# A change to a kernel

A Trainium2 kernel in Tile. Each change is traced through the code before it is run; then its result is given, and at the end why.

## The inputs

From the reference program:

~~~python
D_MODEL = 2048
BATCH = 1
SEQ = 256
DEPTH = 1
MIX_WIDTH = D_MODEL
ATTN_WIDTH = MIX_WIDTH // 2
CONV_WIDTH = MIX_WIDTH - ATTN_WIDTH
HEAD_DIM = 128
N_HEADS = ATTN_WIDTH // HEAD_DIM
CONV_GROUP = 128
N_CONV_GROUPS = CONV_WIDTH // CONV_GROUP
CONV_K = 3
IN_WIDTH = 3 * ATTN_WIDTH + 3 * CONV_WIDTH
MOBA_BLOCK = 256
MOBA_TOPK = 3
Q_CHUNK = 32
D_FF = 5632
FFN_CONV_K = 3
EPS = 1e-6
NEG_INF = -1e30
kernel_name = "hybrid_moba_shortconv_convffn_block"
_drawn_inputs = setup_inputs
def setup_inputs(seed: int = 0) -> dict:
    key = jax.random.key(seed)
    ks = jax.random.split(key, 20)
    f32 = jnp.float32
    nrm = lambda k, shape, s: jax.random.normal(k, shape, f32) * s
    gain = lambda k, shape: 1.0 + 0.02 * jax.random.normal(k, shape, f32)
    return {
        "x": jax.random.normal(ks[0], (BATCH, SEQ, D_MODEL), f32),
        "c": jax.random.normal(ks[1], (BATCH, D_MODEL), f32),
        "w_ada": nrm(ks[2], (DEPTH, D_MODEL, 6 * D_MODEL), 0.5 * D_MODEL ** -0.5),
        "b_ada": nrm(ks[3], (DEPTH, 6 * D_MODEL), 0.02),
        "norm1_g": gain(ks[4], (DEPTH, D_MODEL)),
        "w_in": nrm(ks[5], (DEPTH, D_MODEL, IN_WIDTH), D_MODEL ** -0.5),
        "q_norm_g": gain(ks[6], (DEPTH, HEAD_DIM)),
        "k_norm_g": gain(ks[7], (DEPTH, HEAD_DIM)),
        "conv_w": nrm(ks[8], (DEPTH, CONV_K, CONV_WIDTH), CONV_K ** -0.5),
        "conv_b": nrm(ks[9], (DEPTH, CONV_WIDTH), 0.02),
        "attn_out_g": gain(ks[10], (DEPTH, ATTN_WIDTH)),
        "conv_out_g": gain(ks[11], (DEPTH, CONV_WIDTH)),
        "w_out": nrm(ks[12], (DEPTH, MIX_WIDTH, D_MODEL), MIX_WIDTH ** -0.5),
        "norm2_g": gain(ks[13], (DEPTH, D_MODEL)),
        "w_ffn_up": nrm(ks[14], (DEPTH, D_MODEL, 2 * D_FF), D_MODEL ** -0.5),
        "ffn_conv_w": nrm(ks[15], (DEPTH, FFN_CONV_K, 2 * D_FF), FFN_CONV_K ** -0.5),
        "ffn_conv_b": nrm(ks[16], (DEPTH, 2 * D_FF), 0.02),
        "w_ffn_down": nrm(ks[17], (DEPTH, D_FF, D_MODEL), D_FF ** -0.5),
    }
def setup_inputs(seed=0):
    import zlib
    import numpy as np
    out = dict(_drawn_inputs(seed))
    spreads = {}
    factors = {'norm1_g': 7.366,
     'q_norm_g': 8.0,
     'k_norm_g': 8.0,
     'conv_b': 8.0,
     'attn_out_g': 8.0,
     'conv_out_g': 8.0,
     'norm2_g': 8.0,
     'ffn_conv_b': 8.0}
    for name, (base, spread) in spreads.items():
        noise = np.random.default_rng([zlib.crc32(name.encode()), seed]).standard_normal(out[name].shape)
        drawn = base * np.exp(spread * noise) if base else spread * noise
        out[name] = __import__('jax').numpy.asarray(drawn.astype(out[name].dtype))
    for name, factor in factors.items():
        out[name] = (out[name] * factor).astype(out[name].dtype)
    return out
~~~

## The kernel

This version passes the check below.

~~~python
from contextlib import ExitStack
import concourse.bass as bass
import concourse.tile as tile
from concourse import mybir
from concourse.masks import make_identity
from concourse._compat import with_exitstack
F32 = mybir.dt.float32
F32R = mybir.dt.float32r
AF = mybir.ActivationFunctionType
ALU = mybir.AluOpType
AX = mybir.AxisListType
P = 128
D = 2048
S = 256
NK = D // P
ATT = 1024
HD = 128
NH = 8
DFF = 5632
EPS = 1e-6
SCALE = HD ** -0.5
NEG = -1e30
SH1, SC1, G1, SH2, SC2, G2 = range(6)
@with_exitstack
def tile_block(
    ctx: ExitStack,
    tc: tile.TileContext,
    x, c, w_ada, b_ada, norm1_g, w_in, q_norm_g, k_norm_g, conv_w, conv_b,
    attn_out_g, conv_out_g, w_out, norm2_g, w_up, fcw, fcb, w_down, out,
):
    nc = tc.nc
    mm = nc.tensor.matmul
    act = nc.scalar.activation
    V = nc.vector
    const = ctx.enter_context(tc.tile_pool(name="const", bufs=1))
    sb = ctx.enter_context(tc.tile_pool(name="sb", bufs=1))
    ps = ctx.enter_context(tc.tile_pool(name="ps", bufs=1, space=bass.MemoryType.PSUM))
    ctx.enter_context(tc.manual_schedule())
    def bank(name):
        return ps.tile([P, 512], F32, tag="b", bufs=8, name=name)
    def t2k(name, dt=F32):
        return sb.tile([P, 512], dt, tag="t2k", bufs=N_T2K, name=name)
    def t1k(name, dt=F32):
        return sb.tile([P, 256], dt, tag="t1k", bufs=N_T1K, name=name)
    def small(n, name):
        return sb.tile([P, n], F32, tag="small", bufs=16, name=name, padded_shape=[P, 32])
    N_T2K, N_T1K, N_RAW, N_HL = 52, 8, 4, 3
    def rows(name, srcs):
        n = sum(r for _, r in srcs)
        t = const.tile([n, P], F32, name=name)
        at = 0
        for src, r in srcs:
            nc.scalar.dma_start(t[at:at + r, :], src.rearrange("(r p) -> r p", p=P))
            at += r
        return t, n
    vc, _ = rows("vc", [(c[0], 16)])
    ident = const.tile([P, P], F32, name="ident")
    make_identity(nc, ident)
    ones = const.tile([P, P], F32, name="ones")
    nc.vector.memset(ones, 1.0)
    c32 = const.tile([P, P], F32, name="c32")
    nc.vector.memset(c32, 1.0 / 32.0)
    mask = const.tile([P, 384], F32, name="mask")
    nc.gpsimd.memset(mask, 0.0)
    for a in (0, 256):
        nc.gpsimd.affine_select(out=mask[:, a:a + 128], in_=mask[:, a:a + 128],
                                compare_op=ALU.is_ge, fill=NEG, base=0,
                                pattern=[[-1, 128]], channel_multiplier=1)
    def to_cols(v, n, name):
        p = bank("pv_" + name)
        nc.tensor.transpose(p[:, :n], v[:n, :], ident[:n, :n])
        t = const.tile([P, n], F32, name=name)
        V.tensor_copy(t, p[:, :n])
        return t
    def rsqrt_a(ss, n, scale):
        m, t = small(n, "rsm"), small(n, "rst")
        V.tensor_scalar(m, ss, scale, EPS, op0=ALU.mult, op1=ALU.add)
        act(t, m, AF.Sqrt)
        return m, t
    def rsqrt_b(r, m, t):
        V.reciprocal(out=r, in_=t)
        V.scalar_tensor_tensor(out=t, in0=r, scalar=-0.5, in1=r, op0=ALU.mult, op1=ALU.mult)
        V.tensor_tensor(out=t, in0=t, in1=m, op=ALU.mult)
        V.scalar_tensor_tensor(out=r, in0=t, scalar=1.5, in1=r, op0=ALU.add, op1=ALU.mult)
    def rsqrt(r, ss, n, scale):
        rsqrt_b(r, *rsqrt_a(ss, n, scale))
    pending, ready = [], []
    def want(issue):
        pending.append(issue)
    def load_next():
        if pending:
            t = sb.tile([P, 4, 512], F32, tag="raw", bufs=N_RAW, name="raw")
            pending.pop(0)(t)
            ready.append(t)
    def take():
        t = ready.pop(0)
        return t
    def w_load(w, k0, nk, cols):
        def issue(t):
            if len(cols) == 1:
                a, n = cols[0]
                nc.sync.dma_start(
                    t[:, :nk, :n], w[0, k0 * P:(k0 + nk) * P, a:a + n].rearrange("(k p) f -> p k f", p=P))
            else:
                at = 0
                for a, n in cols:
                    nc.sync.dma_start(
                        t[:, :nk, at:at + n],
                        w[0, k0 * P:(k0 + nk) * P, a:a + n].rearrange("(k p) f -> p k f", p=P))
                    at += n
        return issue
    splits, halfway = [], []
    def split_hi(nk):
        t = take()
        hi = sb.tile([P, 4, 512], F32R, tag="hi", bufs=N_HL, name="hi")
        act(hi[:, :nk], t[:, :nk], AF.Copy)
        halfway.append((t, hi, nk))
    def split_lo():
        t, hi, nk = halfway.pop(0)
        lo = sb.tile([P, 4, 512], F32R, tag="lo", bufs=N_HL, name="lo")
        V.tensor_tensor(out=lo[:, :nk], in0=t[:, :nk], in1=hi[:, :nk].bitcast(F32), op=ALU.subtract)
        splits.append((hi, lo))
        load_next()
    csil = const.tile([P, NK], F32, name="csil")
    crep = const.tile([P, NK, 32], F32, name="crep")
    A1 = const.tile([P, NK], F32, name="A1")
    B1 = const.tile([P, NK], F32, name="B1")
    A2 = const.tile([P, NK], F32, name="A2")
    B2 = const.tile([P, NK], F32, name="B2")
    class Ada:
        def __init__(self, part, c0, pe, n=512):
            self.part, self.c0, self.pe, self.n = part, c0, pe, n
            self.rows = 2048 // n
            self.tiles = NK // self.rows
            self.nch = n // P
            self.acc = None
        def want(self, r):
            a = self.part * D + self.c0 * P
            k0 = r * self.rows
            def issue(t):
                nc.sync.dma_start(self.view(t), w_ada[0, k0 * P:(k0 + self.rows) * P, a:a + self.n]
                                  .rearrange("(k p) f -> p k f", p=P))
            return issue
        def view(self, t):
            return t.rearrange("p a b -> p (a b)").rearrange("p (k f) -> p k f", f=self.n)
        def consume(self, r):
            t = self.view(take())
            if self.pe:
                if r == 0:
                    self.acc = bank(f"ada{self.part}_{self.c0}")[:, :self.n]
                for j in range(self.rows):
                    q = 32 * (j % 4)
                    mm(self.acc[q:q + 32, :], crep[:, self.rows * r + j, :], t[:, j, :],
                       start=(r == 0 and j < 4), stop=(r == self.tiles - 1 and j >= self.rows - 4),
                       tile_position=(0, q))
            else:
                if r == 0:
                    self.acc = t2k(f"ada{self.part}_{self.c0}")[:, :self.n]
                for j in range(self.rows):
                    i = self.rows * r + j
                    if i == 0:
                        V.tensor_scalar(self.acc, t[:, j, :], csil[:, i:i + 1], None, op0=ALU.mult)
                    else:
                        V.scalar_tensor_tensor(out=self.acc, in0=t[:, j, :], scalar=csil[:, i:i + 1],
                                               in1=self.acc, op0=ALU.mult, op1=ALU.add)
            load_next()
        def evac(self):
            if self.pe:
                ev = t2k(f"adae{self.part}_{self.c0}")[:, :self.n]
                act(ev, self.acc, AF.Copy)
                self.acc = ev
            if self.part in (G1, G2):
                self.bias = t2k(f"gb{self.part}_{self.c0}")
                a = self.part * D + self.c0 * P
                nc.sync.dma_start(self.bias, b_ada[0:1, a:a + self.n].to_broadcast([P, self.n]))
        def cols(self):
            m = self.nch
            p = bank(f"adac{self.part}_{self.c0}")
            for k in range(m):
                nc.tensor.transpose(p[:, k * P:(k + 1) * P], self.acc[:, k * P:(k + 1) * P], ident)
            z = small(4, "adaz")[:, :m]
            if self.pe:
                V.tensor_reduce(out=z, in_=p[:, :self.n].rearrange("p (k j r) -> p k j r", j=4, r=32)[:, :, :, 0],
                                axis=AX.X, op=ALU.add)
            else:
                for k in range(m):
                    act(self.acc[:, k * P:(k + 1) * P], p[:, k * P:(k + 1) * P], AF.Copy,
                        accum_out=z[:, k:k + 1])
            b = bcol[:, self.part * NK + self.c0:self.part * NK + self.c0 + m]
            s = slice(self.c0, self.c0 + m)
            if self.part in (SH1, SH2):
                V.tensor_tensor(out=(B1 if self.part == SH1 else B2)[:, s], in0=z, in1=b, op=ALU.add)
            else:
                A, g = (A1, g1n) if self.part == SC1 else (A2, g2n)
                V.scalar_tensor_tensor(out=z, in0=z, scalar=1.0, in1=b, op0=ALU.add, op1=ALU.add)
                V.tensor_tensor(out=A[:, s], in0=z, in1=g[:, s], op=ALU.mult)
        def spread(self):
            p = bank(f"adab{self.part}_{self.c0}")
            mm(p, c32 if self.pe else ones, self.acc, start=True, stop=True)
            V.tensor_tensor(out=self.bias, in0=p, in1=self.bias, op=ALU.add)
            gB[self.part, self.c0 // 4] = self.bias
    gB = {}
    slots, tasks, extra = [], {}, {}
    def at(i, f, *a):
        tasks.setdefault(i, []).append((f, a))
    hT = {}
    pacc = {}
    mainp = {}
    QK = ["q0", "k0", "v0", "q1", "k1", "v1"]
    CV = ["c0", "x0", "g0", "c1", "x1", "g1"]
    COL = {"q0": 0, "q1": 1, "k0": 2, "k1": 3, "v0": 4, "v1": 5, "g0": 6, "g1": 7, "c0": 8, "c1": 9,
           "x0": 10, "x1": 11}
    ORDER = QK + CV
    SLICES = [(0, 4), (4, 10), (10, 16)]
    def halves(v):
        return v[:, :256], v[:, 256:]
    def mm_tok(key, hi, lo, kts, nk, first, last, by_t=False):
        if first:
            mainp[key] = [bank(f"m{key}{t}") for t in range(2)]
        order = [(k, t) for t in range(2) for k in range(nk)] if by_t else [(k, t) for k in range(nk) for t in range(2)]
        for k, t in order:
            o = mainp[key][t]
            a, b = (v[:, t * P:(t + 1) * P] for v in kts[k])
            mm(o, a, hi[:, k], start=(first and k == 0), stop=False)
            mm(o, a, lo[:, k], start=False, stop=False)
            mm(o, b, hi[:, k], start=False, stop=(last and k == nk - 1))
    def evac_in(f, si):
        for t in range(2):
            p = mainp[f, si][t]
            if si == 0:
                pacc[f, t] = t2k(f"pa_{f}{t}")
                act(pacc[f, t], p, AF.Copy)
            else:
                V.tensor_tensor(out=pacc[f, t], in0=p, in1=pacc[f, t], op=ALU.add)
    in_last = {}
    for si, (ka, kb) in enumerate(SLICES):
        for f in ORDER:
            n = 4 if kb - ka == 4 else 3
            for k in range(ka, kb, n):
                first, last = k == ka, k + n == kb
                def go(hi, lo, f=f, si=si, k=k, n=n, first=first, last=last):
                    mm_tok((f, si), hi, lo, [halves(hT[k + j]) for j in range(n)], n, first, last)
                slots.append((w_load(w_in, k, n, [(COL[f] * 512, 512)]), n, go))
            at(len(slots), evac_in, f, si)
            if si == 2:
                in_last[f] = len(slots)
    N_IN = len(slots)
    mixT = {}
    x1, x1T = {}, {}
    ss2 = const.tile([P, 4, 2], F32, name="ss2")
    rAC = {}
    def load_x():
        for t in range(2):
            for f in range(4):
                x1[t, f] = t2k(f"x1_{t}{f}")
                nc.sync.dma_start(x1[t, f], x[0, t * P:(t + 1) * P, f * 512:(f + 1) * 512])
    def evac_a(f):
        for t in range(2):
            y = t2k(f"y{f}{t}")
            V.scalar_tensor_tensor(out=y, in0=mainp["A", f][t], scalar=rAC["A"][:, t:t + 1], in1=gB[G1, f],
                                   op0=ALU.mult, op1=ALU.mult)
            V.tensor_tensor(out=x1[t, f], in0=y, in1=x1[t, f], op=ALU.add)
    def evac_c(f):
        for t in range(2):
            y = t2k(f"z{f}{t}")
            V.scalar_tensor_tensor(out=y, in0=mainp["C", f][t], scalar=rAC["C"][:, t:t + 1], in1=gB[G1, f],
                                   op0=ALU.mult, op1=ALU.mult)
            V.tensor_tensor(out=x1[t, f], in0=y, in1=x1[t, f], op=ALU.add)
    def evac_out(f):
        ys = [t2k(f"y{f}{t}") for t in range(2)]
        for t in range(2):
            act(ys[t], mainp["A", f][t], AF.Copy, scale=rAC["A"][:, t:t + 1])
        for t in range(2):
            y = ys[t]
            V.scalar_tensor_tensor(out=y, in0=mainp["C", f][t], scalar=rAC["C"][:, t:t + 1], in1=y,
                                   op0=ALU.mult, op1=ALU.add)
            V.tensor_tensor(out=y, in0=y, in1=gB[G1, f], op=ALU.mult)
            V.tensor_tensor(out=x1[t, f], in0=y, in1=x1[t, f], op=ALU.add)
    def sq_out(f):
        for t in range(2):
            act(t2k("x1s"), x1[t, f], AF.Square, accum_out=ss2[:, f, t:t + 1])
    def tr_out(f):
        for h in range(2):
            p = bank(f"x1t{f}{h}")
            for k in range(2):
                for t in range(2):
                    nc.tensor.transpose(p[:, k * 256 + t * P:k * 256 + (t + 1) * P],
                                        x1[t, f][:, (2 * h + k) * P:(2 * h + k + 1) * P], ident)
            x1T[f * 2 + h] = t2k(f"x1T{f}{h}")
            act(x1T[f * 2 + h], p, AF.Copy)
    def ss_part():
        V.tensor_reduce(out=ss2[:, 3], in_=ss2[:, :3].rearrange("p f t -> p t f"), axis=AX.X, op=ALU.add)
        V.tensor_scalar(ss2[:, 3], ss2[:, 3], 1.0 / D, EPS, op0=ALU.mult, op1=ALU.add)
        act(small(2, "pre"), ss2[:, 3], AF.Sqrt)
    seq = [(g, part, k) for part, k0 in (("A", 0), ("C", 8)) for k in (k0, k0 + 4) for g in (0, 1)]
    seq += [(g, part, k) for g in (2, 3) for part, k0 in (("A", 0), ("C", 8)) for k in (k0, k0 + 4)]
    for n, (f, part, k) in enumerate(seq):
        def go(hi, lo, part=part, f=f, k=k, tf=n == len(seq) - 1):
            mm_tok((part, f), hi, lo, [halves(mixT[k + j]) for j in range(4)], 4, k % 8 == 0, k % 8 == 4, tf)
        slots.append((w_load(w_out, k, 4, [(f * 512, 512)]), 4, go))
        i = len(slots)
        if f < 3 and k == 12:
            at(i, evac_out, f)
            at(i + 1, sq_out, f)
            at(i + 2, tr_out, f)
        elif f == 3 and k == 4:
            at(i, evac_a, f)
            at(i, ss_part)
    N_OUT = len(slots)
    h2T, gT, zp = {}, {}, {}
    rB = const.tile([P, 256], F32, name="rB")
    def norm2():
        m, q, r = small(2, "n2m"), small(2, "n2q"), small(2, "n2r")
        for t in range(2):
            act(t2k("x1s"), x1[t, 3], AF.Square, accum_out=q[:, t:t + 1])
        V.scalar_tensor_tensor(out=m, in0=q, scalar=1.0 / D, in1=ss2[:, 3], op0=ALU.mult, op1=ALU.add)
        act(q, m, AF.Sqrt)
        rsqrt_b(r, m, q)
        d = t1k("n2d")
        for t in range(2):
            V.tensor_scalar(d[:, t * P:(t + 1) * P], ident, r[:, t:t + 1], None, op0=ALU.mult)
        p = bank("n2b")
        mm(p[:, :256], ones, d, start=True, stop=True)
        V.tensor_copy(rB, p[:, :256])
    def h2_chunks(ks):
        ts = {}
        for n in range(len(ks) + 1):
            if n < len(ks):
                k = ks[n]
                xt = x1T[k // 2][:, (k % 2) * 256:(k % 2) * 256 + 256]
                t = ts[k] = t1k("h2f")
                V.scalar_tensor_tensor(out=t, in0=xt, scalar=A2[:, k:k + 1], in1=rB, op0=ALU.mult, op1=ALU.mult)
                h2T[k] = t2k(f"h2_{k}", F32R)
                act(h2T[k][:, :256], t, AF.Identity, bias=B2[:, k:k + 1])
            if n:
                k = ks[n - 1]
                V.scalar_tensor_tensor(out=h2T[k][:, 256:], in0=ts[k], scalar=B2[:, k:k + 1],
                                       in1=h2T[k][:, :256].bitcast(F32), op0=ALU.add, op1=ALU.subtract)
    at(N_OUT, evac_c, 3)
    at(N_OUT, norm2)
    at(N_OUT, h2_chunks, range(8))
    at(N_OUT + 1, tr_out, 3)
    ub, uy = {}, {}
    def up_sum(grp):
        new = grp not in ub
        c = [t2k(f"ub{grp}") for _ in range(2)]
        for ft in range(4):
            act(c[ft // 2][:, (ft % 2) * 256:(ft % 2) * 256 + 256], zp[grp][ft][:, 256:], AF.Copy)
        for ft in range(4):
            d = c[ft // 2][:, (ft % 2) * 256:(ft % 2) * 256 + 256]
            V.tensor_tensor(out=d, in0=zp[grp][ft][:, :256], in1=d, op=ALU.add)
        if new:
            ub[grp] = c
        else:
            for a, b in zip(ub[grp], c):
                V.tensor_tensor(out=a, in0=a, in1=b, op=ALU.add)
        del zp[grp]
    def up_conv(grp):
        uy[grp] = [t2k(f"uy{grp}") for _ in range(2)]
        for w in range(2):
            for j in range(2):
                i = w * 44 + 2 * grp + j
                b, y = (v[w][:, j * 256:(j + 1) * 256] for v in (ub[grp], uy[grp]))
                act(y, b, AF.Identity, bias=fcols[3][:, i:i + 1], scale=fcols[2][:, i:i + 1])
        for w in range(2):
            for j in range(2):
                i = w * 44 + 2 * grp + j
                b, y = (v[w][:, j * 256:(j + 1) * 256] for v in (ub[grp], uy[grp]))
                V.scalar_tensor_tensor(out=y[:, 1:], in0=b[:, :255], scalar=fcols[1][:, i:i + 1], in1=y[:, 1:],
                                       op0=ALU.mult, op1=ALU.add)
                V.scalar_tensor_tensor(out=y[:, 2:], in0=b[:, :254], scalar=fcols[0][:, i:i + 1], in1=y[:, 2:],
                                       op0=ALU.mult, op1=ALU.add)
        del ub[grp]
        act(uy[grp][0], uy[grp][0], AF.Silu)
    def up_gate(grp):
        g, u = uy.pop(grp)
        V.tensor_tensor(out=g, in0=g, in1=u, op=ALU.mult)
        hi, lo = t2k(f"gh{grp}", F32R), t2k(f"gl{grp}", F32R)
        act(hi, g, AF.Copy)
        V.tensor_tensor(out=lo, in0=g, in1=hi.bitcast(F32), op=ALU.subtract)
        for j in range(2):
            gT[2 * grp + j] = (hi[:, j * 256:(j + 1) * 256], lo[:, j * 256:(j + 1) * 256])
    dacc = {}
    def evac_down(seg, f):
        for t in range(2):
            p = mainp["D", seg, f][t]
            if seg == 0:
                dacc[t, f] = t2k(f"da{t}{f}")
                act(dacc[t, f], p, AF.Copy)
            elif seg < len(SEGS) - 1:
                V.tensor_tensor(out=dacc[t, f], in0=p, in1=dacc[t, f], op=ALU.add)
            else:
                y = t2k(f"d{f}{t}")
                V.tensor_tensor(out=y, in0=p, in1=gB[G2, f], op=ALU.mult)
                V.tensor_tensor(out=y, in0=y, in1=x1[t, f], op=ALU.add)
                nc.sync.dma_start(out[0, t * P:(t + 1) * P, f * 512:(f + 1) * 512], y)
    def gate_down(f):
        for t in range(2):
            V.tensor_tensor(out=dacc[t, f], in0=dacc[t, f], in1=gB[G2, f], op=ALU.mult)
            V.tensor_tensor(out=x1[t, f], in0=dacc[t, f], in1=x1[t, f], op=ALU.add)
    SEGS = [(0, 8), (8, 13), (13, 18), (18, 22)]
    for seg, (ga, gb_) in enumerate(SEGS):
        for ks in ([(0, 8), (8, 16)] if seg == 0 else [(0, 16)]):
            if ks == (8, 16):
                UP_2 = len(slots)
            for grp in range(ga, gb_):
                for k in range(ks[0], ks[1], 4):
                    def go(hi, lo, grp=grp, k=k, ks=ks):
                        if k == ks[0]:
                            zp[grp] = [bank(f"z{grp}_{ft}") for ft in range(4)]
                        for j in range(4):
                            xt = h2T[k + j]
                            first, last = k + j == ks[0], k + j == ks[1] - 1
                            for ft in range(4):
                                o = zp[grp][ft]
                                wh, wl = hi[:, j, ft * P:(ft + 1) * P], lo[:, j, ft * P:(ft + 1) * P]
                                if last:
                                    mm(o[:, :256], wl, xt[:, :256], start=False, stop=False)
                                mm(o, wh, xt, start=first, stop=last)
                                if not last:
                                    mm(o[:, :256], wl, xt[:, :256], start=False, stop=False)
                    slots.append((w_load(w_up, k, 4, [(grp * 256, 256), (DFF + grp * 256, 256)]), 4, go))
                at(len(slots), up_sum, grp)
                if ks[1] == 16:
                    d = grp // 2 if seg == 0 else 0
                    at(len(slots) + 1 + d, up_conv, grp)
                    at(len(slots) + 2 + d, up_gate, grp)
        ka, kb = 2 * ga, 2 * gb_
        if seg == len(SEGS) - 1:
            for f in range(4):
                at(len(slots) - 8 + 2 * f, gate_down, f)
        if seg == 1:
            UP_3 = len(slots)
        cuts = {16: (4, 4, 4, 4), 10: (4, 3, 3), 8: (3, 3, 2)}[kb - ka]
        parts = []
        for f in range(0, 4, 2):
            k = ka
            for n in cuts:
                parts += [(f, k, n), (f + 1, k, n)]
                k += n
        for f, k, n in parts:
            def go(hi, lo, seg=seg, f=f, k=k, n=n, ka=ka, kb=kb):
                mm_tok(("D", seg, f), hi, lo, [gT[k + j] for j in range(n)], n, k == ka, k + n == kb)
            slots.append((w_load(w_down, k, n, [(f * 512, 512)]), n, go))
            if k + n == kb:
                at(len(slots), evac_down, seg, f)
    def over(a, b, groups):
        n, total = 0, sum(g.tiles for g in groups)
        for g in groups:
            for r in range(g.tiles):
                s = a + n * (b - a) // total
                extra.setdefault(s, []).append((g, r))
                n += 1
            at(s + 1, g.evac)
            at(s + 2, g.spread if g.part in (G1, G2) else g.cols)
            if g.part in (SH1, SH2):
                ks = range(g.c0, g.c0 + g.nch)
                if g.part == SH1:
                    at(s + 3, h_chunks, ks)
                elif g.c0 >= 8:
                    at(s + 3, h2_chunks, ks)
    ada_init = [Ada(SC1, 0, True), Ada(SH1, 0, True)]
    def h_chunks(ks):
        ts = {}
        for n in range(len(ks) + 1):
            if n < len(ks):
                k = ks[n]
                xt = xnT[k // 2][:, (k % 2) * 256:(k % 2) * 256 + 256]
                t = ts[k] = t1k("hf")
                V.tensor_scalar(t, xt, A1[:, k:k + 1], B1[:, k:k + 1], op0=ALU.mult, op1=ALU.add)
                hT[k] = t2k(f"h{k}", F32R)
                act(hT[k][:, :256], t, AF.Copy)
            if n:
                k = ks[n - 1]
                V.tensor_tensor(out=hT[k][:, 256:], in0=ts[k], in1=hT[k][:, :256].bitcast(F32), op=ALU.subtract)
    over(0, 10, [Ada(SC1, 4, True), Ada(SH1, 4, False), Ada(SC1, 8, True, 256), Ada(SH1, 8, False, 256)])
    over(10, 31, [Ada(SC1, 10, False, 256), Ada(SH1, 10, False, 256), Ada(SC1, 12, False), Ada(SH1, 12, False)])
    over(31, 60, [Ada(G1, 0, False), Ada(G1, 4, True), Ada(G1, 8, True), Ada(G1, 12, True),
                  Ada(SC2, 0, True), Ada(SH2, 0, True)])
    over(60, 73, [Ada(SC2, 4, False), Ada(SH2, 4, False), Ada(SC2, 8, True)])
    over(N_OUT - 2, UP_2 - 4, [Ada(SH2, 8, True), Ada(SC2, 12, True), Ada(SH2, 12, True)])
    over(UP_3, UP_3 + 32, [Ada(G2, 4 * i, False) for i in range(4)])
    ssq = const.tile([P, 32], F32, name="ssq")
    rqk = const.tile([P, 32], F32, name="rqk")
    ssA = const.tile([P, 2], F32, name="ssA")
    def col(which, t, h):
        return (h // 4) * 16 + (0 if which == "q" else 8) + t * 4 + h % 4
    def qk_stat(f):
        which, half = f[0], int(f[1])
        for t in range(2):
            y = t2k("sqj")
            for j in range(4):
                i = col(which, t, 4 * half + j)
                act(y[:, j * P:(j + 1) * P], pacc[f, t][:, j * P:(j + 1) * P], AF.Square,
                    accum_out=ssq[:, i:i + 1])
    def qk_rs(half):
        return ssq[:, 16 * half:16 * half + 16], rqk[:, 16 * half:16 * half + 16]
    rs = {}
    def qk_root(half):
        rs[half] = rsqrt_a(qk_rs(half)[0], 16, 1.0 / HD)
    def qk_norm(half):
        rsqrt_b(qk_rs(half)[1], *rs[half])
        for w in "qk":
            for t in range(2):
                i = col(w, t, 4 * half)
                p3 = pacc[f"{w}{half}", t].rearrange("p (h d) -> p h d", d=HD)
                V.tensor_tensor(out=p3, in0=p3, in1=rqk[:, i:i + 4].unsqueeze(2).to_broadcast([P, 4, HD]),
                                op=ALU.mult)
    att = {}
    def att_t(h):
        p = bank(f"at{h}")
        for i, w in enumerate("qk"):
            for t in range(2):
                nc.tensor.transpose(p[:, i * 256 + t * P:i * 256 + (t + 1) * P],
                                    pacc[f"{w}{h // 4}", t][:, (h % 4) * P:(h % 4 + 1) * P], ident)
        qT, kT = t1k("qT"), t1k("kT")
        act(qT, p[:, :256], AF.Copy, scale=gq)
        V.tensor_scalar(kT, p[:, 256:], gk, None, op0=ALU.mult)
        att[h] = [qT, kT]
    def att_s(h):
        qT, kT = att[h]
        p = bank(f"as{h}")
        mm(p[:, :128], qT[:, :128], kT[:, :128], start=True, stop=True)
        mm(p[:, 128:384], qT[:, 128:], kT, start=True, stop=True)
        s = t2k("s")[:, :384]
        V.tensor_tensor(out=s, in0=p[:, :384], in1=mask, op=ALU.add)
        m, z = small(2, "m"), small(2, "z")
        V.reduce_max(out=m[:, 0:1], in_=s[:, :128], axis=AX.X)
        V.reduce_max(out=m[:, 1:2], in_=s[:, 128:], axis=AX.X)
        V.tensor_scalar(m, m, -SCALE, None, op0=ALU.mult)
        act(s[:, :128], s[:, :128], AF.Exp, bias=m[:, 0:1], scale=SCALE, accum_out=z[:, 0:1])
        act(s[:, 128:], s[:, 128:], AF.Exp, bias=m[:, 1:2], scale=SCALE, accum_out=z[:, 1:2])
        att[h] = s, z
    def att_n(h):
        s, z = att[h]
        r = small(2, "r")
        V.reciprocal(out=r, in_=z)
        V.tensor_scalar(s[:, :128], s[:, :128], r[:, 0:1], None, op0=ALU.mult)
        V.tensor_scalar(s[:, 128:], s[:, 128:], r[:, 1:2], None, op0=ALU.mult)
        att[h] = s
    def att_p(h):
        s = att[h]
        p = bank(f"ap{h}")
        for j in range(3):
            nc.tensor.transpose(p[:, j * P:(j + 1) * P], s[:, j * P:(j + 1) * P], ident)
        pt = t2k("pt")[:, :384]
        act(pt, p[:, :384], AF.Copy)
        att[h] = pt
    def mix_tile(k, src, gcol):
        mixT[k] = t2k(f"mix{k}", F32R)
        act(mixT[k][:, :256], src, AF.Copy, scale=gcol)
        q = t1k("sq")
        act(q, src, AF.Square)
        V.scalar_tensor_tensor(out=mixT[k][:, 256:], in0=src, scalar=gcol,
                               in1=mixT[k][:, :256].bitcast(F32), op0=ALU.mult, op1=ALU.subtract)
        return q
    def att_o(h):
        pt = att[h]
        p = bank(f"ao{h}")
        v = [pacc[f"v{h // 4}", t][:, (h % 4) * P:(h % 4 + 1) * P] for t in range(2)]
        mm(p[:, :256], v[0], pt[:, :256], start=True, stop=False)
        mm(p[:, 128:256], v[1], pt[:, 256:], start=False, stop=True)
        att[h] = (p, mix_tile(h, p[:, :256], gA[:, h:h + 1]))
    def att_q(h):
        p, q = att.pop(h)
        for t in range(2):
            mm(p[:, 256 + t:257 + t], q[:, t * P:(t + 1) * P], ones[:, 0:1], start=True, stop=True)
        if h == 0:
            V.tensor_copy(ssA, p[:, 256:258])
        else:
            V.tensor_tensor(out=ssA, in0=p[:, 256:258], in1=ssA, op=ALU.add)
    def out_norm(w, s):
        r = const.tile([P, 2], F32, name="r" + w)
        rsqrt(r, s, 2, 1.0 / ATT)
        rAC[w] = r
    for half in range(2):
        for w in "qk":
            at(in_last[f"{w}{half}"], qk_stat, f"{w}{half}")
        at(in_last[f"k{half}"] + 1, qk_root, half)
        at(in_last[f"k{half}"] + 2, qk_norm, half)
        s0 = in_last[f"v{half}"] + 2
        for j in range(4):
            h = 4 * half + j
            for i, f in enumerate((att_t, att_s, att_n, att_p, att_o, att_q)):
                at(s0 + 3 * j // 2 + i, f, h)
    at(s0 + 10, out_norm, "A", ssA)
    ssC = const.tile([P, 2], F32, name="ssC")
    cv, cq = {}, {}
    def conv_p(half):
        for t in range(2):
            a, b = pacc[f"c{half}", t], pacc[f"x{half}", t]
            V.tensor_tensor(out=a, in0=a, in1=b, op=ALU.mult)
    def tr_tok(f, h):
        p = bank(f"tr{f}{h}")
        for k in range(2):
            for t in range(2):
                nc.tensor.transpose(p[:, k * 256 + t * P:k * 256 + (t + 1) * P],
                                    pacc[f, t][:, (2 * h + k) * P:(2 * h + k + 1) * P], ident)
        return p
    def conv_c(half, h):
        p = tr_tok(f"c{half}", h)
        for k in range(2):
            i = 4 * half + 2 * h + k
            s = p[:, k * 256:(k + 1) * 256]
            y = t1k("cv")
            act(y, s, AF.Identity, bias=cb[:, i:i + 1], scale=cw[2][:, i:i + 1])
            V.scalar_tensor_tensor(out=y[:, 1:], in0=s[:, :255], scalar=cw[1][:, i:i + 1], in1=y[:, 1:],
                                   op0=ALU.mult, op1=ALU.add)
            V.scalar_tensor_tensor(out=y[:, 2:], in0=s[:, :254], scalar=cw[0][:, i:i + 1], in1=y[:, 2:],
                                   op0=ALU.mult, op1=ALU.add)
            cv[i] = y
    def conv_g(half, h):
        p = tr_tok(f"g{half}", h)
        for k in range(2):
            y = cv[4 * half + 2 * h + k]
            V.tensor_tensor(out=y, in0=p[:, k * 256:(k + 1) * 256], in1=y, op=ALU.mult)
    def conv_m(half, h):
        for k in range(2):
            i = 4 * half + 2 * h + k
            cq[i] = mix_tile(8 + i, cv.pop(i), gC[:, i:i + 1])
    def conv_q(half):
        p = bank(f"cq{half}")
        for j in range(4):
            q = cq.pop(4 * half + j)
            for t in range(2):
                mm(p[:, t * 4 + j:t * 4 + j + 1], q[:, t * P:(t + 1) * P], ones[:, 0:1], start=True, stop=True)
        r = small(2, "cqs")
        V.tensor_reduce(out=r, in_=p[:, :8].rearrange("p (t j) -> p t j", t=2), axis=AX.X, op=ALU.add)
        if half == 0:
            V.tensor_copy(ssC, r)
        else:
            V.tensor_tensor(out=ssC, in0=r, in1=ssC, op=ALU.add)
    for half in range(2):
        s = in_last[f"x{half}"]
        at(s, conv_p, half)
        at(s + 1, conv_c, half, 0)
        at(s + 2, conv_c, half, 1)
        s = in_last[f"g{half}"]
        at(s + 1, conv_g, half, 0)
        at(s + 2, conv_g, half, 1)
        at(s + 2, conv_m, half, 0)
        at(s + 3, conv_m, half, 1)
        at(s + 4, conv_q, half)
    at(N_IN + 5, out_norm, "C", ssC)
    at(N_IN + 2, load_x)
    LA = 2
    consume = []
    steps = [("a", g, r) for g in ada_init for r in range(g.tiles)]
    consume += steps[:-1] + [("w", 0), steps[-1], ("w", 1)]
    for i in range(len(slots)):
        if i + LA < len(slots):
            consume.append(("w", i + LA))
        consume += [("a", g, r) for g, r in extra.get(i, [])]
    for e in consume:
        want(slots[e[1]][0] if e[0] == "w" else e[1].want(e[2]))
    load_next()
    load_next()
    xr = []
    for t in range(2):
        r = sb.tile([P, 4, 512], F32, tag="hi", bufs=N_HL, name="xr").rearrange("p a b -> p (a b)")
        nc.sync.dma_start(r, x[0, t * P:(t + 1) * P, :])
        xr.append(r)
    load_next()
    load_next()
    ccol = to_cols(vc, 16, "ccol")
    act(csil, ccol, AF.Silu)
    v1, n1 = rows("v1", [(norm1_g[0], 16), (norm2_g[0], 16), (conv_w[0, 0], 8), (conv_w[0, 1], 8),
                         (conv_w[0, 2], 8), (conv_b[0], 8), (attn_out_g[0], 8), (conv_out_g[0], 8),
                         (q_norm_g[0], 1), (k_norm_g[0], 1)])
    v2, n2 = rows("v2", [(b_ada[0], 96)])
    V.tensor_copy(crep, csil.unsqueeze(2).to_broadcast([P, NK, 32]))
    for _, g, r in steps[:4]:
        g.consume(r)
    v1c = to_cols(v1, n1, "v1c")
    bcol = to_cols(v2, n2, "bcol")
    g1n, g2n = v1c[:, 0:16], v1c[:, 16:32]
    cw = [v1c[:, 32 + 8 * k:40 + 8 * k] for k in range(3)]
    cb, gA, gC = v1c[:, 56:64], v1c[:, 64:72], v1c[:, 72:80]
    gq, gk = v1c[:, 80:81], v1c[:, 81:82]
    s = small(8, "n1s")
    junk = [t2k("j1") for _ in range(4)]
    for t in range(2):
        for j in range(4):
            act(junk[j], xr[t][:, j * 512:(j + 1) * 512], AF.Square, accum_out=s[:, 4 * t + j:4 * t + j + 1])
    s2 = small(2, "n1t")
    V.tensor_reduce(out=s2, in_=s.rearrange("p (t j) -> p t j", t=2), axis=AX.X, op=ALU.add)
    r1 = small(2, "n1r")
    rsqrt(r1, s2, 2, 1.0 / D)
    for t in range(2):
        V.tensor_scalar(xr[t], xr[t], r1[:, t:t + 1], None, op0=ALU.mult)
    for _, g, r in steps[4:6]:
        g.consume(r)
    xnT = {}
    for j in range(8):
        p = bank(f"xn{j}")
        for k in range(2):
            for t in range(2):
                nc.tensor.transpose(p[:, k * 256 + t * P:k * 256 + (t + 1) * P],
                                    xr[t][:, (2 * j + k) * P:(2 * j + k + 1) * P], ident)
        xnT[j] = t2k(f"xnT{j}")
        act(xnT[j], p, AF.Copy)
    for _, g, r in steps[6:-1]:
        g.consume(r)
    split_hi(slots[0][1])
    split_lo()
    steps[-1][1].consume(steps[-1][2])
    for g in ada_init:
        g.evac()
    for g in ada_init:
        g.cols()
    h_chunks(range(4))
    split_hi(slots[1][1])
    split_lo()
    vf = [rows(f"vf{k}", [(src, 88)])[0] for k, src in
          enumerate((fcw[0, 0], fcw[0, 1], fcw[0, 2], fcb[0]))]
    fcols = []
    def ffn_cols():
        for k, v in enumerate(vf):
            fcols.append(to_cols(v, 88, f"fc{k}"))
    at(6, ffn_cols)
    for i in range(len(slots)):
        if i + LA < len(slots):
            split_hi(slots[i + LA][1])
        for f, a in tasks.pop(i, []):
            f(*a)
        if i + LA < len(slots):
            split_lo()
        hi, lo = splits.pop(0)
        slots[i][2](hi, lo)
        for g, r in extra.get(i, []):
            g.consume(r)
    for i in sorted(tasks):
        for f, a in tasks[i]:
            f(*a)
_INS = ['x', 'c', 'w_ada', 'b_ada', 'norm1_g', 'w_in', 'q_norm_g', 'k_norm_g', 'conv_w', 'conv_b',
        'attn_out_g', 'conv_out_g', 'w_out', 'norm2_g', 'w_ffn_up', 'ffn_conv_w', 'ffn_conv_b',
        'w_ffn_down']
_OUTS = [((1, 256, 2048), 'float32')]
def kernel(**inputs):
    import numpy as _np
    import concourse.bacc as _bacc
    import concourse.tile as _tile
    from concourse import mybir as _mybir
    from concourse.bass_utils import run_bass_kernel_spmd as _run
    nc = _bacc.Bacc("TRN2", target_bir_lowering=False, num_devices=1)
    arrays, args = {}, []
    for name in _INS:
        a = _np.ascontiguousarray(inputs[name])
        arrays[f"in_{name}_dram"] = a
        args.append(nc.dram_tensor(f"in_{name}_dram", a.shape, _mybir.dt.from_np(a.dtype), kind="ExternalInput").ap())
    for i, (shape, dtype) in enumerate(_OUTS):
        dt = _mybir.dt.from_np(_np.dtype(dtype))
        args.append(nc.dram_tensor(f"out_{i}_dram", shape, dt, kind="ExternalOutput").ap())
    with _tile.TileContext(nc) as tc:
        tile_block(tc, *args)
    r = _run(nc, [arrays], core_ids=[0])
    got = tuple(r.results[0][f"out_{i}_dram"] for i in range(len(_OUTS)))
    return got[0]
~~~

## The check

Each version is built for the chip and then run in the instruction-level simulator with its race detector on. The run must end, and the outputs must be finite and agree with the reference within bounds. A version can fail by a data race, a semaphore race, a deadlock, NaN or inf, wrong values, a read of memory that it has not written, or a refusal by the build. The simulator fills memory that was never written with NaN and refuses most reads of bytes that still belong to an earlier tile. Tile gives a tile its slot at its first write; tiles of one tag take their slots in the order in which the code first writes them, while other ready work may be reordered; a deadlock over slots is found when the kernel is built.

## Change 1, to the kernel above

~~~diff
--- before.py
+++ after.py
@@ -266,12 +266,14 @@
             V.scalar_tensor_tensor(out=y, in0=mainp["C", f][t], scalar=rAC["C"][:, t:t + 1], in1=gB[G1, f],
                                    op0=ALU.mult, op1=ALU.mult)
             V.tensor_tensor(out=x1[t, f], in0=y, in1=x1[t, f], op=ALU.add)
+    ya = {}
+    def hold_a(f):
+        for t in range(2):
+            ya[t, f] = t2k(f"y{f}{t}")
+            act(ya[t, f], mainp["A", f][t], AF.Copy, scale=rAC["A"][:, t:t + 1])
     def evac_out(f):
-        ys = [t2k(f"y{f}{t}") for t in range(2)]
-        for t in range(2):
-            act(ys[t], mainp["A", f][t], AF.Copy, scale=rAC["A"][:, t:t + 1])
-        for t in range(2):
-            y = ys[t]
+        for t in range(2):
+            y = ya[t, f]
             V.scalar_tensor_tensor(out=y, in0=mainp["C", f][t], scalar=rAC["C"][:, t:t + 1], in1=y,
                                    op0=ALU.mult, op1=ALU.add)
             V.tensor_tensor(out=y, in0=y, in1=gB[G1, f], op=ALU.mult)
@@ -299,7 +301,9 @@
             mm_tok((part, f), hi, lo, [halves(mixT[k + j]) for j in range(4)], 4, k % 8 == 0, k % 8 == 4, tf)
         slots.append((w_load(w_out, k, 4, [(f * 512, 512)]), 4, go))
         i = len(slots)
-        if f < 3 and k == 12:
+        if f < 3 and k == 4:
+            at(i, hold_a, f)
+        elif f < 3 and k == 12:
             at(i, evac_out, f)
             at(i + 1, sq_out, f)
             at(i + 2, tr_out, f)
@@ -408,17 +412,19 @@
                     def go(hi, lo, grp=grp, k=k, ks=ks):
                         if k == ks[0]:
                             zp[grp] = [bank(f"z{grp}_{ft}") for ft in range(4)]
-                        for j in range(4):
+                        order = [(j, ft) for ft in range(4) for j in range(4)]
+                        if grp == 0:
+                            order.sort()
+                        for j, ft in order:
                             xt = h2T[k + j]
                             first, last = k + j == ks[0], k + j == ks[1] - 1
-                            for ft in range(4):
-                                o = zp[grp][ft]
-                                wh, wl = hi[:, j, ft * P:(ft + 1) * P], lo[:, j, ft * P:(ft + 1) * P]
-                                if last:
-                                    mm(o[:, :256], wl, xt[:, :256], start=False, stop=False)
-                                mm(o, wh, xt, start=first, stop=last)
-                                if not last:
-                                    mm(o[:, :256], wl, xt[:, :256], start=False, stop=False)
+                            o = zp[grp][ft]
+                            wh, wl = hi[:, j, ft * P:(ft + 1) * P], lo[:, j, ft * P:(ft + 1) * P]
+                            if last:
+                                mm(o[:, :256], wl, xt[:, :256], start=False, stop=False)
+                            mm(o, wh, xt, start=first, stop=last)
+                            if not last:
+                                mm(o[:, :256], wl, xt[:, :256], start=False, stop=False)
                     slots.append((w_load(w_up, k, 4, [(grp * 256, 256), (DFF + grp * 256, 256)]), 4, go))
                 at(len(slots), up_sum, grp)
                 if ks[1] == 16:
@@ -444,13 +450,17 @@
             slots.append((w_load(w_down, k, n, [(f * 512, 512)]), n, go))
             if k + n == kb:
                 at(len(slots), evac_down, seg, f)
-    def over(a, b, groups):
+    def over(a, b, groups, weave=False):
         n, total = 0, sum(g.tiles for g in groups)
-        for g in groups:
-            for r in range(g.tiles):
-                s = a + n * (b - a) // total
-                extra.setdefault(s, []).append((g, r))
-                n += 1
+        todo = [(r / g.tiles, i, g, r) for i, g in enumerate(groups) for r in range(g.tiles)]
+        if weave:
+            todo.sort(key=lambda e: e[:2])
+        for _, i, g, r in todo:
+            s = a + n * (b - a) // total
+            extra.setdefault(s, []).append((g, r))
+            n += 1
+            if r < g.tiles - 1:
+                continue
             at(s + 1, g.evac)
             at(s + 2, g.spread if g.part in (G1, G2) else g.cols)
             if g.part in (SH1, SH2):
@@ -475,9 +485,9 @@
                 V.tensor_tensor(out=hT[k][:, 256:], in0=ts[k], in1=hT[k][:, :256].bitcast(F32), op=ALU.subtract)
     over(0, 10, [Ada(SC1, 4, True), Ada(SH1, 4, False), Ada(SC1, 8, True, 256), Ada(SH1, 8, False, 256)])
     over(10, 31, [Ada(SC1, 10, False, 256), Ada(SH1, 10, False, 256), Ada(SC1, 12, False), Ada(SH1, 12, False)])
-    over(31, 60, [Ada(G1, 0, False), Ada(G1, 4, True), Ada(G1, 8, True), Ada(G1, 12, True),
-                  Ada(SC2, 0, True), Ada(SH2, 0, True)])
-    over(60, 73, [Ada(SC2, 4, False), Ada(SH2, 4, False), Ada(SC2, 8, True)])
+    over(31, 36, [Ada(G1, 0, False), Ada(G1, 4, True)], True)
+    over(36, 60, [Ada(G1, 8, True), Ada(G1, 12, True), Ada(SC2, 0, True), Ada(SH2, 0, True), Ada(SC2, 4, True)])
+    over(60, 73, [Ada(SH2, 4, False), Ada(SC2, 8, True)], True)
     over(N_OUT - 2, UP_2 - 4, [Ada(SH2, 8, True), Ada(SC2, 12, True), Ada(SH2, 12, True)])
     over(UP_3, UP_3 + 32, [Ada(G2, 4 * i, False) for i in range(4)])
     ssq = const.tile([P, 32], F32, name="ssq")
@@ -642,7 +652,7 @@
         at(s + 3, conv_m, half, 1)
         at(s + 4, conv_q, half)
     at(N_IN + 5, out_norm, "C", ssC)
-    at(N_IN + 2, load_x)
+    at(58, load_x)
     LA = 2
     consume = []
     steps = [("a", g, r) for g in ada_init for r in range(g.tiles)]
~~~

### Trace

1. Hunks in order.
 - `hold_a` added, with dict `ya`; `evac_out` now reads `ya[t, f]`. Touches tag `t2k`, banks of `mainp["A", f]`, `rAC["A"]`.
 - Task schedule: `f < 3 and k == 4` registers `hold_a`.
 - Up-projection `go`: loop order becomes `ft` outer, `j` inner, except for `grp == 0`. Touches `zp` banks.
 - `over` gains `weave`; tasks are registered at each group's last tile.
 - The over(31,60) and over(60,73) calls are regrouped; `SC2,4` becomes a PE group.
 - `load_x` moves from N_IN + 2 to 58.

2. Slot numbers. Input slices take 12 + 24 + 24 slots, so N_IN = 60. In slice 2, `in_last` is q0 38, k0 40, v0 42, q1 44, k1 46, v1 48, c0 50, x0 52, g0 54, c1 56, x1 58, g1 60. `seq` starts A0 g0/g1 at 60, 61; A4 at 62, 63; C8 at 64, 65; C12 at 66, 67; g=2 at 68 to 71; g=3 at 72 to 75. N_OUT = 76.

3. Is `ya` written before it is read, with `rAC["A"]` present? `hold_a` runs at 63, 64 and 70 for f = 0, 1, 2; `evac_out` at 67, 68 and 72. `at(s0 + 10, out_norm, "A", ssA)` uses s0 = 50, so slot 60, after the last `att_q` at 50 + 4 + 5 = 59. `rAC["C"]` comes at 65, before 67. A0's last matmul is slot 62, and tasks of 63 come after it. f = 3 falls through both f < 3 tests to `elif f == 3 and k == 4`, unchanged. The activation reads PSUM, writes fp32 SBUF and takes a [P,1] scale, which ScalarE allows. This closes.

4. Does the up-projection still accumulate correctly? Per bank `o`, the first trip k = 0, j = 0 has `mm(o, wh, xt, start=first, ...)` on all 512 columns, then the low part on 256. The last trip has low first and then `stop=last`. Interchanging loops changes only the order between the four `zp[grp][ft]`, which are four separate banks. The Trainium skill's PSUM page says a first matmul clears bits over its own bank only, so one bank's start cannot wipe another's sums. For grp 0, `order.sort()` restores (j, ft), the former order. `xt` is picked per j, and every index is covered once.

5. `over` without weave: `todo` lists groups in order, n and s as before, and `continue` skips registration until `r == g.tiles - 1`, giving the former s. With weave, the key `e[:2]` never compares Ada objects, and each group's r stays ascending, so `r == 0` creates the accumulator first.
 - over(31,36): s = 31, 31, 32, 32, 33, 34, 34, 35. G1,0 ends at 34 (evac 35, spread 36); G1,4 ends at 35 (evac 36, spread 37).
 - over(36,60): 20 tiles, s = 36 + 24n//20. G1,8 ends 39, G1,12 ends 44, SC2,0 ends 49, SH2,0 ends 54, SC2,4 ends 58 (evac 59, cols 60).
 - over(60,73): s = 60, 61, 63, 64, 66, 68, 69, 71. SH2,4 ends 69 (cols 71); SC2,8 ends 71 (cols 73).
 `consume` appends ("w", i + LA) and then extra[i]; the run takes in that same order. Each take is followed by one `load_next`, so the four `raw` slots still match their data.

6. Are the columns of A2 and B2 ready for their readers? `at(N_OUT, h2_chunks, range(8))` runs at 76 and needs SC2,0 at 51, SH2,0 at 56, SC2,4 at 60 and SH2,4 at 71. Chunks 8 to 11 follow SH2,8, which starts at 74, after SC2,8's cols at 73. `gB[G1, f]` is complete at 36, 37, 41 and 46, long before 67. SC2,4 on the PE takes the `crep` branch, evacuates to `ev`, and `cols` reduces four row groups; `bcol`, `g2n` and `crep` exist before the loop. No missing producer.

7. Could the PE groups run out of the 8 banks?
 - Slots 31 to 36: main pair 2, G1,4 one, transient cols or spread one. G1,4's evac is a task of 36, and G1,8's first matmul comes at the end of 36.
 - Slots 48 to 58: main 2, Ada 1, `ao` 1 with its `att_q` registered before the next head's `att_o`, plus one transient.
 - Slots 61 to 73: SC2,8 holds one from 61 to 72. At 61 A0 and A1 hold 4, total 5. At 62 a `tr_tok` bank makes 6. At 63 and 64 `hold_a` releases the A pairs before C0 begins at 64; C1 at 65 makes 5. `evac_out` at 67 and 68 frees those before A2's 68. A2 is held at 70 before C2 opens, and A3 opens at 72 after C2's evac. `tr_out` and cols add one or two transients.
 The maximum found is below 8. Under the old order A0, A1, C0 and C1 filled all 8; a PE bank started at 61 would not fit there, and the earlier `hold_a` is what makes room.

8. Does the early `load_x` overfill the 52 `t2k` slots and stall the sync queue for ever? Its place is last in slot 58's tasks, since it is registered last. By then `att_o` for head 7 (54 + 4 = 58) has read v1, and `conv_p` half 1 has read x1's field. Live there: hT 10..15, 6; mixT 0..7 and 8..11, 12; pacc c1 and g1, 4; G1 biases, 4. SC2,4 is in PSUM. That is 26, and eight x1 tiles make 34, plus a few short temporaries. Room remains.

9. Other `t2k` peaks. At slot 32: pacc 24, hT 4..15 12, xnT 2, G1,0's accumulator 1, total 39. At 36: pacc 24, hT 4..9 gone after slot 35 so 6, G1,0 accumulator and bias 2, G1,4 ev and bias 2, total 34 plus temporaries. At 64: mixT 16, x1 8, biases 4, `ya` 4, SH2,4's accumulator 1, total 33. At 74: mixT 16, x1 8, x1T 4 to 6, bias 1, y temporaries, under 40. From 76 mixT is dead, and the later plan is unchanged. The longer `ya` lifetime fits.

10. Are there new orderings that Tile does not see? `ya`, `x1` and the Ada tiles are ordinary pool tiles, so dependencies follow their accesses. `x1` is first read at 67 through the DMA that wrote it. `evac_out` writes `y` in place over `in1=y`, as an elementwise same-address update. `small` tiles `adaz` remain one per cols with the last read in cols itself, so 16 slots are not strained.

11. Weighing. No fault was met on any step. The riskiest new access is SC2,8's PE bank, opened at slot 61 beside the four A banks; `at(i, hold_a, f)` at 63 and 64 frees those before C0 and C1 open. Second is the eight-tile `load_x` at 58, covered by a live count near 34 of 52. The forecast is a pass, with the remaining doubt in exact slot counts of the temporaries.

Verdict before the run: it passes the check (chance of passing: 91 in 100).

### Result

The version passed the check.

## Why change 1 passed

A near version deadlocked:

~~~text
DeadlockException: Deadlock detected!
Tile adac3_4_3375 (needed by I-3376, InstMatmult from kernel.py::180) is waiting for a slot of tag 'b' of pool 'ps' (bufs=8); all of that tag's slots are held by m('A', 0)0_3095, m('A', 0)1_3096, m('A', 1)0_3141, m('A', 1)1_3142, m('C', 0)0_3300, m('C', 0)1_3301, m('C', 1)0_3347, m('C', 1)1_3348.
Tile raw_3388 (needed by I-3389, InstDMACopy from kernel.py::141) is waiting for a slot of tag 'raw' (without tag= or offset=, a tile's tag is its name) of pool 'sb' (bufs=4); all of that tag's slots are held by raw_3280, raw_3298, raw_3330, raw_3345.
[cut]
~~~

From that version to this one:

~~~diff
--- before.py
+++ after.py
@@ -267,10 +267,12 @@
                                    op0=ALU.mult, op1=ALU.mult)
             V.tensor_tensor(out=x1[t, f], in0=y, in1=x1[t, f], op=ALU.add)
+    ya = {}
+    def hold_a(f):
+        for t in range(2):
+            ya[t, f] = t2k(f"y{f}{t}")
+            act(ya[t, f], mainp["A", f][t], AF.Copy, scale=rAC["A"][:, t:t + 1])
     def evac_out(f):
-        ys = [t2k(f"y{f}{t}") for t in range(2)]
-        for t in range(2):
-            act(ys[t], mainp["A", f][t], AF.Copy, scale=rAC["A"][:, t:t + 1])
-        for t in range(2):
-            y = ys[t]
+        for t in range(2):
+            y = ya[t, f]
             V.scalar_tensor_tensor(out=y, in0=mainp["C", f][t], scalar=rAC["C"][:, t:t + 1], in1=y,
                                    op0=ALU.mult, op1=ALU.add)
@@ -300,5 +302,7 @@
         slots.append((w_load(w_out, k, 4, [(f * 512, 512)]), 4, go))
         i = len(slots)
-        if f < 3 and k == 12:
+        if f < 3 and k == 4:
+            at(i, hold_a, f)
+        elif f < 3 and k == 12:
             at(i, evac_out, f)
             at(i + 1, sq_out, f)
@@ -482,7 +486,7 @@
     over(0, 10, [Ada(SC1, 4, True), Ada(SH1, 4, False), Ada(SC1, 8, True, 256), Ada(SH1, 8, False, 256)])
     over(10, 31, [Ada(SC1, 10, False, 256), Ada(SH1, 10, False, 256), Ada(SC1, 12, False), Ada(SH1, 12, False)])
-    over(31, 36, [Ada(G1, 0, False), Ada(G1, 4, True)])
+    over(31, 36, [Ada(G1, 0, False), Ada(G1, 4, True)], True)
     over(36, 60, [Ada(G1, 8, True), Ada(G1, 12, True), Ada(SC2, 0, True), Ada(SH2, 0, True), Ada(SC2, 4, True)])
-    over(60, 73, [Ada(SH2, 4, False), Ada(SC2, 8, True)])
+    over(60, 73, [Ada(SH2, 4, False), Ada(SC2, 8, True)], True)
     over(N_OUT - 2, UP_2 - 4, [Ada(SH2, 8, True), Ada(SC2, 12, True), Ada(SH2, 12, True)])
     over(UP_3, UP_3 + 32, [Ada(G2, 4 * i, False) for i in range(4)])
@@ -649,5 +653,5 @@
         at(s + 4, conv_q, half)
     at(N_IN + 5, out_norm, "C", ssC)
-    at(N_IN + 2, load_x)
+    at(58, load_x)
     LA = 2
     consume = []
~~~

The tightest place is the eight `b` banks of PSUM around slots 61 to 67. `adac3_4` in the message is the `cols` bank of `Ada(SH2, 4, False)`. In the near version its four tiles ran first, at 60, 61, 63 and 64, so `cols` fell at slot 66. The A banks of f = 0 and 1 were read only inside `evac_out`, at 67 and 68, while the C pairs opened at 64 and 65: four pairs, eight banks, the holders the message lists. The transposes written at 66 precede the slot 66 matmuls that finish C for f = 0, so no C bank could come free. The `act` calls of `evac_out` that read the A banks need no C sum, but they are written at 67, behind the `act` calls of `cols` on ScalarE that wait for those transposes; the message shows the A banks still held. The `raw` wait follows from that stall.

Now `at(i, hold_a, f)` copies the A pairs out at 63 and 64, before C0 and C1 open. The weave moves `cols` to 71 but opens the PE bank of `SC2, 8` at 61. By count, weave without `hold_a` would need a ninth bank at 65, and `hold_a` alone would leave room at 66 (both not run). The deciding rule is from code and message: a tag's slots are handed out in the written order of first writes, a bank is freed only after its last access, and under `manual_schedule` an instruction that waits for a slot holds up everything written after it on its engine.

On a chip. No chip run of this version is shown, and a pass in the simulator leaves that open.

The trace in hindsight. The forecast was right. Step 7 decided it: the bank count, with `hold_a` freeing both A pairs before C0 opens at 64. No step's conclusion is false, but step 9 counts too high at 74: `mixT` 0 to 7 have their last readers in the slot 72 and 73 matmuls, so 8 of those 16 tiles are still live, and its bound of 40 holds all the more. Its remark that the four pairs "filled all 8" matches the message's list of holders; the trace feared a PE bank at 61, while the near run failed on a `cols` bank at 66, the same shortage with another ninth tile. Recounted and correct: `in_last`, tile slots in step 5, 26 and 34 live `t2k` tiles in step 8, and 39, 34 and 33 in step 9. The pass settles the doubt left about temporaries in `t2k`.

To carry over. When a change moves a transpose or matmul that takes a PSUM bank between open accumulation pairs, count the banks held at that slot, and check that the reader which frees one does not stand behind the new request, either through its data or in its engine's queue.
